# A change to a kernel

A Trainium2 kernel in raw Bass. Each change is traced through the code before it is run; then its result is given, and at the end why.

## The inputs

From the reference program:

~~~python
D_MODEL = 1024
BATCH = 1
SEQ = 512
DEPTH = 2
DEC_BATCH = 8
DEC_SEQ = 1
PAST_LEN = 1024
PAGE_SIZE = 128
HEAD_DIM = 64
ROT_DIM = HEAD_DIM // 4
ROPE_THETA = 500000.0
ATTN_SCALE = HEAD_DIM ** -0.5
A_HEADS = 12
A_KV_HEADS = 4
IDX_HEADS = 8
IDX_DIM = 64
IDX_SCALE = (IDX_HEADS * IDX_DIM) ** -0.5
TOPK_MAX = 256
B_GROUPS = ((128, 1), (512, 4), (2048, 16))
B_HEADS = 4
MEM_LEN = 256
MEM_HEADS = 4
D_FF = 2816
EPS = 1e-6
Q_BLOCK = 128
N_A = (DEPTH + 1) // 2
N_B = DEPTH // 2
A_IN = (A_HEADS + 2 * A_KV_HEADS + MEM_HEADS) * HEAD_DIM + IDX_HEADS * IDX_DIM + IDX_DIM + IDX_HEADS
A_OUT = (A_HEADS + MEM_HEADS) * HEAD_DIM
B_IN = (len(B_GROUPS) * 3 * B_HEADS + MEM_HEADS) * HEAD_DIM
B_OUT = (B_HEADS + MEM_HEADS) * HEAD_DIM
kernel_name = 'dsa_dilated_hybrid_decoder_step'
~~~

The reference program's inputs, by name, type and shape:

~~~text
x_prompt: float32 [1, 512, 1024]
x_sample: float32 [8, 1, 1024]
cache_kv_a: float32 [1, 80, 128, 2, 4, 64]
cache_kidx_a: float32 [1, 80, 128, 64]
state_kv_b1: float32 [1, 8, 128, 2, 4, 64]
state_kv_b2: float32 [1, 8, 512, 2, 4, 64]
state_kv_b3: float32 [1, 8, 1024, 2, 4, 64]
cache_mem_kv: float32 [2, 8, 256, 2, 4, 64]
page_table: int32 [8, 8]
mem_prompt: float32 [1, 256, 1024]
ffn_norm: float32 [2, 2, 1024]
w_ffn_in: float32 [2, 2, 1024, 5632]
w_ffn_out: float32 [2, 2, 2816, 1024]
mix_norm: float32 [2, 1024]
mem_norm: float32 [2, 1024]
w_mem_kv: float32 [2, 1024, 512]
w_in_a: float32 [1, 1024, 2120]
w_out_a: float32 [1, 1024, 1024]
w_in_b: float32 [1, 1024, 2560]
w_out_b: float32 [1, 512, 1024]
final_norm: float32 [1024]
~~~

## The kernel

This version passes the check below. Parts that the changes do not touch are left out, as marked.

~~~python
from contextlib import ExitStack
import concourse.bass as bass
from concourse import mybir
F32 = mybir.dt.float32
F32R = mybir.dt.float32r
I32 = mybir.dt.int32
ALU = mybir.AluOpType
ACT = mybir.ActivationFunctionType
AX_X = mybir.AxisListType.X
P = 128
D = 1024
KT = D // P
SEQ, NSAMP = 512, 8
T = SEQ + NSAMP
# ... lines 15 to 20 left out
MEM = 256
# ... lines 22 to 29 left out
CH = 2048
# ... lines 31 to 50 left out
    for what, kind, layer in (("key", "idx", 0), ("key", "mem", 0), ("key", "a", 0), ("value", "mem", 0),
                              ("value", "a", 0), ("key", "mem", 1), ("key", "b", 1), ("value", "mem", 1),
                              ("value", "b", 1)):
# ... lines 54 to 69 left out
def pairs_mem(first_out):
    return [dict(kind="mem", blk=blk, tile=tile, cols=MEM, kv=2 * tile, out=first_out + tile)
# ... lines 72 to 74 left out
def build(nc, ins, outs):
    plan, n_chunks = chunk_plan()
    with ExitStack() as ctx:
        def sb(name, shape, dt=F32):
            return ctx.enter_context(nc.sbuf_tensor(name, shape, dt))
        def sem(name):
            return ctx.enter_context(nc.semaphore(name))
        arena_at = (nc.sbuf_base + 31) // 32 * 32
        arena = sb("arena", [P, (2 * KT + 24) * T + 4 * CH])
        def placed(name, shape, dt, at):
            return nc.alloc_sbuf_tensor_at(name, shape, dt, offset=arena_at + 4 * at)
        y = sb("y", [P, KT, T])
        X_AT, ACT_AT, W_AT = 0, 2 * KT * T, (2 * KT + 24) * T
        xh = placed("xh", [P, KT, T], F32R, X_AT)
        xl = placed("xl", [P, KT, T], F32R, X_AT + KT * T)
        acth = placed("acth", [P, 12, T], F32R, ACT_AT)
        actl = placed("actl", [P, 12, T], F32R, ACT_AT + 12 * T)
        raw = sb("raw", [P, 2, CH])
        wh = placed("wh", [P, 2, CH], F32R, W_AT)
        wl = placed("wl", [P, 2, CH], F32R, W_AT + 2 * CH)
        tg = sb("tg", [P, 2, T])
        tu = sb("tu", [P, 2, T])
# ... lines 97 to 100 left out
        memk = sb("memk", [P, 2, 2, MEM])
        memv = sb("memv", [P, 2, 2, MEM])
        gains = sb("gains", [P, 9, KT])
        cosf = sb("cosf", [P, T])
        sinf = sb("sinf", [P, T])
        ident = sb("ident", [P, P])
        ones = sb("ones", [P, P])
        causal = sb("causal", [P, P])
        small = sb("small", [P, 64 + 64 + 96 + 8 + 32])
# ... lines 110 to 126 left out
        ring = sb("ring", [P, 2, CH])
        ring_w = placed("ring_w", [P, 4, CH], F32, W_AT)
        pages = sb("pages", [1, NSAMP * NPAGE], I32)
        epsb = sb("epsb", [P, 1])
        e8, selm, offb = small[0:8, 0:64], small[0:64, 64:72], small[0:32, 232:256]
# ... lines 132 to 134 left out
        tiles = placed("tiles", [P, 16, T], F32, ACT_AT)
        VALUES_AT = ACT_AT + 16 * T
        a_tiles = [tiles[:, i, :] for i in range(16)]
        a_v = placed("a_v", [P, NBLK, 256], F32, VALUES_AT)
        a_vs = placed("a_vs", [8, 256], F32, VALUES_AT + 3584)
        a_maskb = placed("a_maskb", [P, 1152], F32, VALUES_AT + 1280)
        a_sc = placed("a_sc", [P, 1152], F32, VALUES_AT + 2432)
        b_tiles = a_tiles[:14]
        b_v = placed("b_v", [P, 3, NBLK, 256], F32, VALUES_AT)
        b_vs = placed("b_vs", [8, 3, 256], F32, VALUES_AT + 3072)
# ... lines 145 to 147 left out
        pbuf = placed("pbuf", [P, 2 * KT * T], F32, X_AT)
        ptb = placed("ptb", [P, 2, 512], F32, X_AT + 3072)
        oinv = tg[:, :, 2 * P:3 * P]
        diag = tg[:, :, 0:2 * P].rearrange("p s (h q) -> p s h q", h=2)
        ot = placed("ot", [P, KT, T], F32, X_AT + KT * T)
# ... lines 153 to 156 left out
        qa = qblk[:, 0:512]
        arow, mrow = work, tu[:, 0, 0:MEM]
        arowt = qblk[:, 512:1536].rearrange("p (i r) -> p i r", r=P)
        mrowt = tu[:, 1, 0:256].rearrange("p (i r) -> p i r", r=P)
        arown = grp[0:NSAMP, :]
        rows_out = work[:, 0:1024].rearrange("p (n c) -> p n c", c=256)
        OUT_AT = [96, 0]
        mraw = placed("mraw", [P, KT, MEM], F32, ACT_AT)
        mh = [placed("mh0", [P, KT, MEM], F32R, ACT_AT + 2048),
# ... lines 166 to 172 stand in the diff
        ps = ctx.enter_context(nc.psum_tensor("ps", [P, 8, 512], F32))
        psf = ps[:, :, :].rearrange("p b c -> p (b c)")
        def halves(x):
# ... lines 176 to 182 stand in the diff
        w_head = sem("w_head"); w_rest = sem("w_rest"); w_used = sem("w_used")
        x_head = sem("x_head"); x_rest = sem("x_rest"); sq_ready = sem("sq_ready"); ssum_done = sem("ssum_done")
        rms_ready = sem("rms_ready"); rms_read = sem("rms_read"); tok_read = sem("tok_read")
        rstd_ready = sem("rstd_ready"); rtok_ready = sem("rtok_ready")
        gate_ready = sem("gate_ready"); up_ready = sem("up_ready")
        silu_ready = sem("silu_ready"); hid_ready = sem("hid_ready")
        act_head = sem("act_head"); act_rest = sem("act_rest"); y_added = sem("y_added")
        m_head = sem("m_head"); m_rest = sem("m_rest"); m_sq = sem("m_sq"); m_sum = sem("m_sum")
        m_rms = sem("m_rms"); m_sqrt = sem("m_sqrt"); m_rstd = sem("m_rstd"); m_first = sem("m_first")
        mkv_done = sem("mkv_done")
        t_ready = sem("t_ready"); raw_ready = sem("raw_ready"); swapped = [sem("swapped0"), sem("swapped1")]; swap_zeroed = sem("swap_zeroed")
        sin_ready = sem("sin_ready"); cos_ready = sem("cos_ready"); roped = sem("roped")
        v_ready = sem("v_ready"); v_done = sem("v_done"); out_first = sem("out_first")
        iw_ready = sem("iw_ready"); iw_done = sem("iw_done")
        ix_ready = sem("ix_ready"); ix_relu = sem("ix_relu"); ix_added = sem("ix_added")
        chain_done = sem("chain_done"); mask_ready = sem("mask_ready")
        sought = sem("sought"); sample_masked = sem("sample_masked")
        rows_scored = sem("rows_scored"); rows_masked = sem("rows_masked"); rows_exp = sem("rows_exp")
        rows_turned = sem("rows_turned"); rows_copied = sem("rows_copied"); rows_inverse = sem("rows_inverse")
        rows_back = sem("rows_back"); rows_stored = sem("rows_stored")
        six_relu = sem("six_relu"); six_sum = sem("six_sum"); six_done = sem("six_done")
        q_zeroed = sem("q_zeroed"); q_placed = sem("q_placed")
        r_loaded = [sem(f"r_loaded{i}") for i in range(SLOTS)]
        r_used = sem("r_used")
        s_ready = sem("s_ready"); s_masked = sem("s_masked"); nmax_ready = sem("nmax_ready")
        exp_ready = sem("exp_ready"); den_ready = sem("den_ready"); p_ready = sem("p_ready")
        pt_ready = sem("pt_ready"); pt_copied = sem("pt_copied"); pv_done = sem("pv_done"); o_stored = sem("o_stored")
        o_ready = sem("o_ready"); o_scale = sem("o_scale")
        ot_head = sem("ot_head"); ot_rest = sem("ot_rest")
        v_moved = sem("v_moved")
        bmask_loaded = [sem("bmask_loaded0"), sem("bmask_loaded1")]
        out_written = sem("out_written"); fin_ready = sem("fin_ready"); copied = sem("copied")
# ... lines 215 to 263 left out
        def slot(i):
            return ring[:, i, :] if i < 2 else ring_w[:, i - 2, :]
# ... lines 266 to 290 left out
        def page_number(eng, at, src):
            return eng.value_load(pages[0:1, at:at + 1], min_val=0, max_val=ins[src].shape[0] - 1)
        def page_numbers(eng, it):
            return [page_number(eng, it["first"] * NPAGE + k, "kpool") for k in range(NPAGE)]
        def load_pages(eng, it, numbers):
            src = "kpool" if it["what"] == "key" else "vpool"
            for k, page in enumerate(numbers):
                eng.dma_start(slot(it["slot"])[:, k * 256:(k + 1) * 256],
                              ins[src][bass.ds(page, 1)].rearrange("a p c -> (a p) c")).then_inc(r_loaded[it["slot"]], 16)
# ... lines 300 to 309 stand in the diff
            for t, src in ((cosf, "cos"), (sinf, "sin"), (causal, "causal")):
                sp.dma_start(t[:, :], ins[src]).then_inc(rope_loaded, 16)
            sp.dma_start(pages[:, :], ins["pages"]).then_inc(pages_loaded, 16)
            def load(n, src):
                sp.wait_ge(w_head, n - 1)
                sp.wait_ge(w_rest, n - 1)
                sp.dma_start(raw[:, n % 2, 0:src.shape[1]], src).then_inc(w_loaded[n % 2], 16)
            def load_loop(n0, src, first, count, cols):
                with sp.Fori(0, count // 2) as i:
                    for b in range(2):
                        sp.wait_ge(w_head, 2 * i + (n0 + b - 1))
                        sp.wait_ge(w_rest, 2 * i + (n0 + b - 1))
                        sp.dma_start(raw[:, (n0 + b) % 2, 0:cols],
                                     src[bass.ds(2 * i + (first + b), 1)].rearrange("a p c -> (a p) c"))\
                            .then_inc(w_loaded[(n0 + b) % 2], 16)
            def ffn_loads(f):
                n = plan[f"ffn{f}"]
                for h in range(2):
                    count = HALF_TILES[h]
                    load_loop(n, ins["w_ffn_in"], f * FT + h * HALF_TILES[0], count, CH)
                    if f == 0:
                        for m in range(KT):
                            load(n + count + m, ins[f"w_ffn_out{h}"][m])
                            index_pages(h * KT + m)
                    else:
                        load_loop(n + count, ins[f"w_ffn_out{h}"], f * KT, KT, count * P)
                    n += count + KT
            def swaps(M, i):
                for t in (2 * i - 4, 2 * i - 3):
# ... lines 339 to 341 left out
                    sp.wait_ge(raw_ready, M["tile0"] + t + 1)
                    sp.wait_ge(swap_zeroed, M["layer"] + 1)
                    if k >= 2:
                        sp.wait_ge(roped, k - 1)
                    for h in (0, HD):
                        for to, at in ((h, h + HD // 8), (h + HD // 8, h)):
                            sp.dma_start(tu[to:to + HD // 8, k % 2, :], M["tiles"][t][at:at + HD // 8, :])\
                              .then_inc(swapped[k % 2], 16)
            kept = {}
            def ring_loads(kind, what, layer):
                for it in items:
                    if (it["kind"], it["what"], it["layer"]) != (kind, what, layer):
                        continue
                    if kind == "a":
                        numbers = kept[it["first"]] if it["first"] in kept else page_numbers(sp, it)
                    if it["after"] is not None:
                        sp.wait_ge(r_used, it["after"] + 1)
                    if it["slot"] >= 2:
                        sp.wait_ge(w_used, mixers[layer]["out_chunk"])
                    if kind == "a":
                        load_pages(sp, it, numbers)
                    else:
                        src = ins[f"{kind}_{what}"] if kind == "b" else ins[f"mem_{what}"][layer]
                        sp.dma_start(slot(it["slot"])[:, 0:src.shape[2]], src[it["first"] // ITEMS[kind][0]])\
                            .then_inc(r_loaded[it["slot"]], 16)
            def index_pages(part):
                b, k0 = part // 2, part % 2 * (NPAGE // 2)
                numbers = [page_number(sp, b * NPAGE + k0 + k, "kidx") for k in range(NPAGE // 2)]
                for k, page in enumerate(numbers):
                    at = (b % 4 // 2 * NPAGE + k0 + k) * P
                    sp.dma_start(ring[64 * (b % 2):64 * (b % 2) + 64, b // 4, at:at + P],
                                 ins["kidx"][bass.ds(page, 1)].rearrange("a p c -> (a p) c")).then_inc(r_loaded[b // 4], 16)
            load(2, ins["w_mem"][2])
            load(3, ins["w_mem"][3])
            sp.wait_ge(pages_loaded, 16)
            ffn_loads(0)
            for i in range(9):
                load(plan["in_a"] + i, ins["w_in_a"][i])
                swaps(mixers[0], i)
            for i in range(2):
                load(plan["out_a"] + i, ins["w_out_a"][i])
            ring_loads("mem", "key", 0)
            for it in items_of("a", "key", 0)[0:KEPT]:
                kept[it["first"]] = page_numbers(sp, it)
# ... lines 386 to 388 left out
            load(plan["out_a"] + 2, ins["w_out_a"][2])
            load(plan["out_a"] + 3, ins["w_out_a"][3])
# ... lines 391 to 393 left out
            for i in range(10):
                load(plan["in_b"] + i, ins["w_in_b"][i])
                swaps(mixers[1], i)
            for i in range(2):
                load(plan["out_b"] + i, ins["w_out_b"][i])
            def values_moved(g):
                for blk in range(NBLK):
                    sp.wait_ge(v_done, mixers[1]["v0"] + 5 * g + blk + 1)
                    for r in range(4):
                        sp.dma_start(b_v[32 * blk:32 * blk + 32, g, r, :], b_nat[g][r:P:4, blk, :]).then_inc(v_moved, 16)
            values_moved(1)
            for r in range(2):
                sp.dma_start(b_mask[r], ins["mask_b"][r]).then_inc(bmask_loaded[r], 16)
# ... lines 407 to 411 left out
            for r in range(2, 4):
                sp.wait_ge(s_masked, 2 * (first_b + 2 * (r - 1)))
                sp.dma_start(b_mask[r % 2], ins["mask_b"][r]).then_inc(bmask_loaded[r % 2], 16)
            ffn_loads(3)
            for m in range(KT):
                sp.wait_ge(fin_ready, m + 1)
                sp.dma_start(outs["y"][:, m, :], y[:, m, :]).then_inc(out_written, 16)
            sp.wait_ge(out_written, 16 * (2 + 4 + 3 + KT))
            sp.wait_ge(copied, 16 * 3 * NSAMP)
        @block.tensor
        def _(pe):
# ... lines 423 to 425 left out
            def product(out, heads, rests, xheads, xrests, nk, before=None):
                for kt in range(nk):
                    if before is not None:
                        before(kt)
                    for i, (w, x) in enumerate(((heads, xheads), (heads, xrests), (rests, xheads))):
                        for o, moving in zip(out, x(kt)):
                            mm = pe.matmul(o, w(kt), moving, start=(kt == 0 and i == 0),
                                           stop=(kt == nk - 1 and i == 2))
                return mm
            def by_halves(buf):
                return lambda kt: [buf[:, kt, h * TH:(h + 1) * TH] for h in range(2)]
            def tile_of(buf, slot, t, width=2):
                return lambda kt: buf[:, slot, (kt * width + t) * P:(kt * width + t + 1) * P]
            def two_banks(b):
                return [ps[:, b + h, 0:TH] for h in range(2)]
            def rms(norm, bank, tok_bank=None):
                pe.wait_ge(ssum_done, KT * (norm + 1))
                for h in range(2):
                    mm = pe.matmul(ps[:, bank + h, 0:TH], ones[:, :], ssum[:, h * TH:(h + 1) * TH], start=True, stop=True)
                if tok_bank is not None:
                    for g in range(2):
                        for tb in range(5 - g):
                            cols, c = tokens(tb, g), rtok_col(tb, g)
                            mm = pe.matmul(ps[0:(NSAMP if tb == 4 else P), tok_bank, c:c + 1], ssum[:, cols],
                                           ones[:, 0:1], start=True, stop=True)
                mm.then_inc(rms_ready, 1)
# ... lines 452 to 458 stand in the diff
                                       stop=True)
                    mm.then_inc(m_rms, 1)
                for layer in range(2):
                    def m_ready(kt, layer=layer):
                        pe.wait_ge(m_head, KT * layer + kt + 1)
                        pe.wait_ge(m_rest, KT * layer + kt + 1)
                    for part in range(2):
                        n = 2 * layer + part
# ... lines 467 to 485 stand in the diff
            def ffn(f):
                n, g, acc, norm = plan[f"ffn{f}"], FT * f, FFN_ACC[f], FFN_NORM[f]
                for h in range(2):
                    count = HALF_TILES[h]
                    def in_chunk(n_, slot, s, gates=None):
                        chunk_ready(n_)
                        for t in range(2):
                            mm = product(two_banks(4 * s + 2 * t), tile_of(wh, slot, t), tile_of(wl, slot, t),
                                         by_halves(xh), by_halves(xl), KT, gates if t == 0 else None)
# ... lines 495 to 499 left out
                    def x_ready(kt):
                        pe.wait_ge(x_head, KT * norm + kt + 1)
# ... lines 502 to 519 left out
                    def out_chunk(n_, slot, b, gates=None):
                        chunk_ready(n_)
                        product(two_banks(4 * b), tile_of(wh, slot, 0, 1), tile_of(wl, slot, 0, 1), by_halves(acth),
# ... lines 523 to 536 left out
            def tiles_in(M, first, last):
                norm, T0 = M["norm"], M["tile0"]
                def x_ready(kt):
                    pe.wait_ge(x_head, KT * norm + kt + 1)
                    pe.wait_ge(x_rest, KT * norm + kt + 1)
                for t in range(first, last):
                    if t < last:
# ... lines 544 to 553 left out
                        mm = product(two_banks(2 * (t % 3)), tile_of(wh, n % 2, t % 2), tile_of(wl, n % 2, t % 2),
                                     by_halves(xh), by_halves(xl), KT, x_ready if t == 0 else None)
                        if M["layer"] == 0 and 0 <= t - SEEK_TILE < len(SHIFTS):
                            pe.wait_ge(sought, t - SEEK_TILE + 1)
                            mm = pe.matmul(ps[:, 2 * (t % 3), SEEK_COL:SEEK_COL + 1], grp[:, :], passed, start=True,
# ... lines 559 to 565 left out
            def values_in(M):
                pe.wait_ge(raw_ready, M["tile0"] + M["ntiles"])
                for i, (g, tb) in enumerate(M["v_units"]):
# ... lines 569 to 575 left out
                    product([ps[0:rows, 2 * (i % 3), 0:256]], lambda kt: xh[:, kt, tokens(tb, 0)],
                            lambda kt: xl[:, kt, tokens(tb, 0)], lambda kt: [wh[:, n % 2, kt * 256:(kt + 1) * 256]],
                            lambda kt: [wl[:, n % 2, kt * 256:(kt + 1) * 256]], KT).then_inc(done, 1)
# ... lines 579 to 658 left out
            def rows_step(what):
# ... lines 660 to 695 left out
                else:
                    pe.wait_ge(rows_copied, 2)
                    pe.transpose(scored[0:NSAMP, 0:P], arow[:, PAST:COLS_A], ident[:, :]).then_inc(rows_turned, 1)
# ... lines 699 to 708 left out
            def rows_step_b(what):
# ... lines 710 to 738 left out
                elif what == "turn_mem_b":
                    pe.wait_ge(rows_exp, 3)
                    for i in range(2):
                        mm = pe.transpose(turned[:, i * P:(i + 1) * P], mrow[:, i * P:(i + 1) * P], ident[:, :])
                    mm.then_inc(rows_turned, 1)
                else:
                    pe.wait_ge(rows_exp, 4)
                    pe.wait_ge(rows_copied, 4)
                    for i, w in enumerate(KEYS_B):
                        pe.transpose(scored[0:w, i * P:(i + 1) * P], brow[:, i * P:i * P + w], ident[:, :])
                    for i in range(3):
                        at = sum(KEYS_B) + NSAMP * i
                        mm = pe.transpose(turned[0:NSAMP, i * P:(i + 1) * P], brow[:, at:at + NSAMP], ident[:, :])
# ... lines 752 to 783 left out
            def rows_finish():
                for n in range(4):
                    for p in range(2):
                        at = 1024 * (1 - n // 2) + 512 * p + 240 * (n % 2)
                        mm = pe.transpose(psf[:, at:at + P], rows_out[:, n, p * P:(p + 1) * P], ident[:, :])
                mm.then_inc(rows_back, 1)
            def indexer():
                pe.wait_ge(raw_ready, 6)
                pe.wait_ge(roped, 5)
                for tb in range(NBLK):
                    mm = pe.transpose(ps[:, 4, tb * 8:tb * 8 + 8], a_tiles[5][0:8, tb * P:(tb + 1) * P], ident[0:8, 0:8])
                mm = pe.matmul(ps[0:64, 5, 0:8], e8, a_tiles[5][0:8, SEQ:T], start=True, stop=True)
                mm.then_inc(iw_ready, 1)
                k = 0
                for blk in range(1, NBLK):
                    for h in range(8):
# ... lines 800 to 802 left out
                        pe.matmul(ps[:, k % 4, 0:(blk + 1) * P], a_tiles[h // 2][rows, blk * P:(blk + 1) * P],
# ... lines 804 to 808 left out
                for pair in range(NSAMP // 2):
# ... lines 810 to 812 left out
                    for j, keys in enumerate((slot(it["slot"])[:, o:o + 512], slot(it["slot"])[:, o + 512:o + PAST],
                                              a_tiles[4][:, SEQ:T])):
                        mm = pe.matmul(ps[0:64, j, 0:keys.shape[1]], stat, keys, start=(pair == 0), stop=(pair == 3))
# ... lines 816 to 818 left out
                for j, (at, w) in enumerate(((0, 512), (512, 512), (PAST, NSAMP))):
                    mm = pe.matmul(ps[:, 4 + j, 0:w], iws[:, :], work[0:64, at:at + w], start=True, stop=True)
                mm.then_inc(six_sum, 1)
                pe.wait_ge(six_done, 3)
            def tiles_out(M):
# ... lines 824 to 826 left out
                    pe.wait_ge(ot_rest, M["ot0"] + kt + 1)
                pe.wait_ge(rows_stored, M["layer"] + 1)
                for m in range(KT):
                    n = M["out_chunk"] + m // per
                    if m % per == 0:
                        chunk_ready(n)
                    if m >= 2:
                        pe.wait_ge(y_added, acc + m - 1)
                    done, _ = out_done(M, m)
# ... lines 836 to 842 stand in the diff
            pe.wait_ge(rope_loaded, 16 * 3)
            tiles_in(A, 0, 6)
            indexer()
            tiles_in(A, 6, 16)
            values_in(A)
            attend(0, pairs[0])
            rows_finish()
            tiles_out(A)
            ffn(1)
# ... lines 852 to 863 left out
        def _(act):
            def split(n, i=None):
                more = 0 if i is None else i
                act.wait_ge(w_loaded[n % 2], 16 * more + 16 * (n // 2 + 1))
                if n >= 2:
                    act.wait_ge(w_used, 2 * more + (n - 1))
                act.activation(wh[:, n % 2, :], raw[:, n % 2, :], ACT.Copy).then_inc(w_head, 1)
            copies = [0]
            def copy_state(count):
                for _ in range(count):
# ... lines 874 to 876 left out
                    act.dma_start(outs[f"state{which}"][b], ins[f"state{which}"][b]).then_inc(copied, 16)
                    copies[0] += 1
            def prepare(norm, m, acc=None, i=None, last=False):
                at = m if i is None else 2 * i + m
                more = 0 if i is None else 2 * i
                if acc is not None:
                    act.wait_ge(y_added, more + (acc + m + 1))
                if norm > 0 or m >= 2:
                    act.wait_ge(ssum_done, more + (KT * norm + m - 1))
                tile = y[:, m, :] if i is None else y[:, bass.ds(at, 1), :].rearrange("p a t -> p (a t)")
                act.activation(tu[:, m % 2, :], tile, ACT.Square).then_inc(sq_ready, 1)
                if not last:
                    gain = gains[:, norm, m:m + 1] if i is None else gains[:, norm, bass.ds(at, 1)]
                    to = xh[:, m, :] if i is None else xh[:, bass.ds(at, 1), :].rearrange("p a t -> p (a t)")
                    act.activation(to, tile, ACT.Identity, scale=gain).then_inc(x_head, 1)
            def root(norm, bank, tok_bank=None):
                act.wait_ge(rms_ready, norm + 1)
                act.activation(halves(rstd[:, :]), bank2(bank), ACT.Sqrt, bias=epsb[:, 0:1], scale=1.0 / D)\
                   .then_inc(rms_read, 1)
                if tok_bank is not None:
                    for r, cols in ((P, slice(0, 4)), (NSAMP, slice(4, 5)), (P, slice(5, 9))):
                        a = act.activation(rtok[0:r, cols], ps[0:r, tok_bank, cols], ACT.Sqrt, bias=epsb[0:r, 0:1],
                                           scale=1.0 / D)
                    a.then_inc(tok_read, 1)
            def memory_keys_values():
                def heads(layer):
# ... lines 903 to 927 stand in the diff
            def ffn(f):
                n, g, acc, norm = plan[f"ffn{f}"], FT * f, FFN_ACC[f], FFN_NORM[f]
                for h in range(2):
                    count = HALF_TILES[h]
                    def in_tile(b, i):
                        act.wait_ge(gate_ready, 2 * i + (g + b + 1))
                        act.activation(tg[:, b, :], tg[:, b, :], ACT.Silu).then_inc(silu_ready, 1)
                        act.wait_ge(hid_ready, 2 * i + (g + b + 1))
                        act.activation(acth[:, bass.ds(2 * i + b, 1), :].rearrange("p a t -> p (a t)"), tg[:, b, :],
                                       ACT.Copy).then_inc(act_head, 1)
                        split(n + b + 2, i)
# ... lines 939 to 947 left out
                    if h == 0:
                        with act.Fori(0, KT // 2) as i:
                            for b in range(2):
                                split(n + b + 2, i)
                    elif f < 3:
                        with act.Fori(0, KT // 2) as i:
                            for b in range(2):
                                prepare(norm_after(f), b, acc, i)
                                split(n + b + 2, i)
                    else:
                        for m in range(KT):
                            prepare(6, m, acc, last=True)
                            if m < KT - 2:
                                split(n + m + 2)
                    n += KT
                    acc += KT
            def tiles_in(M, first, last):
                for t in range(first, last):
                    if t == 0:
                        root(M["norm"], 6, 4)
                    if t % 2 == 1 and M["chunk"] + t // 2 + 2 < M["out_chunk"]:
                        split(M["chunk"] + t // 2 + 2)
            def values_in(M):
                for i, (g, tb) in enumerate(M["v_units"]):
# ... lines 972 to 977 left out
                    act.activation(to, ps[0:rows, 2 * (i % 3), 0:256], ACT.Copy, scale=rtok[0:rows, col:col + 1])\
                       .then_inc(v_done, 1)
                    if tb == 4 and M["chunk"] + M["ntiles"] // 2 + g + 2 < M["out_chunk"]:
                        split(M["chunk"] + M["ntiles"] // 2 + g + 2)
# ... lines 982 to 988 left out
                for to, src in stores:
                    act.dma_start(to, src).then_inc(out_written, 16)
            def exponent(q):
                act.wait_ge(nmax_ready, q["u"] + 1)
                for h in range(2):
                    p, col = pbuf[:, q["p_at"][h]:q["p_at"][h] + q["cols"]], 2 * (q["u"] % 4) + h
                    act.activation(p, p, ACT.Exp, bias=stats[:, 1, col:col + 1], scale=SCALE,
                                   accum_out=stats[:, 2, col:col + 1]).then_inc(exp_ready, 1)
            def copy_turned(q):
                for g, tiles_of in q["groups"]:
# ... lines 999 to 1002 left out
                    act.activation(ptb[:, g % 2, 0:w], ps[:, 4 + g % 2, 0:w], ACT.Copy).then_inc(pt_copied, 1)
# ... lines 1004 to 1028 left out
            def rows_step(k):
# ... lines 1030 to 1046 left out
                elif k == 19:
                    act.wait_ge(rows_turned, 3)
                    act.activation(arown[:, :], ps[0:NSAMP, 2, 0:P], ACT.Copy).then_inc(rows_copied, 1)
# ... lines 1050 to 1072 left out
            def weight_head(layer, c):
                n = mixers[layer]["out_chunk"] + c
                act.wait_ge(r_used, last_in_place(layer, n) + 1)
                split(n)
            def rows_step_b(k):
                if k == 2:
                    act.wait_ge(rows_masked, 3)
                    act.activation(mrow[:, :], mrow[:, :], ACT.Exp, bias=rs[:, 2:3], scale=SCALE, accum_out=rs[:, 3:4])\
# ... lines 1081 to 1085 left out
                elif k == 5:
                    act.wait_ge(rows_masked, 4)
                    act.activation(brow, brow, ACT.Exp, bias=rs[:, 6:7], scale=SCALE, accum_out=rs[:, 7:8])\
# ... lines 1089 to 1095 left out
            def tiles_out(M):
                for m in range(KT):
                    prepare(M["norm"] + 1, m, M["acc"])
                    if (m + 1) % out_tiles_per_chunk(M) == 0:
                        split(M["out_chunk"] + m // out_tiles_per_chunk(M) + 2)
# ... lines 1101 to 1127 left out
        def _(dve):
            def split(n, i=None):
                more = 0 if i is None else 2 * i
                dve.wait_ge(w_head, more + (n + 1))
                dve.tensor_tensor(wl[:, n % 2, :], raw[:, n % 2, :], wh[:, n % 2, :].bitcast(F32), ALU.subtract)\
                   .then_inc(w_rest, 1)
            def prepare(norm, m, i=None):
                more = 0 if i is None else 2 * i
                dve.wait_ge(x_head, more + (KT * norm + m + 1))
                if i is None:
                    tile, gain, head, rest = y[:, m, :], gains[:, norm, m:m + 1], xh[:, m, :], xl[:, m, :]
                else:
                    at = bass.ds(2 * i + m, 1)
                    tile, head, rest = (v[:, at, :].rearrange("p a t -> p (a t)") for v in (y, xh, xl))
                    gain = gains[:, norm, at]
                dve.scalar_tensor_tensor(rest, tile, gain, head.bitcast(F32), ALU.mult, ALU.subtract)\
                   .then_inc(x_rest, 1)
# ... lines 1145 to 1152 left out
            def add_out(scale, m, acc, done, count, i=None):
# ... lines 1154 to 1158 left out
                dve.scalar_tensor_tensor(halves(tile), bank2(4 * (m % 2)), scale, halves(tile), ALU.mult, ALU.add)\
                   .then_inc(y_added, 1)
            def memory_keys_values():
                dve.memset(ones[:, :], 1.0).then_inc(ones_set, 1)
                def rests(layer):
                    for kt in range(KT):
                        dve.wait_ge(m_head, KT * layer + kt + 1)
                        dve.scalar_tensor_tensor(ml[layer][:, kt, :], mraw[:, kt, :], gains[:, 7 + layer, kt:kt + 1],
                                                 mh[layer][:, kt, :].bitcast(F32), ALU.mult, ALU.subtract)\
                           .then_inc(m_rest, 1)
                def take(n):
# ... lines 1170 to 1206 stand in the diff
                    count = HALF_TILES[h]
                    def in_tile(b, i, first=False):
                        more = 2 * i
                        dve.wait_ge(w_used, more + (n + b + 1))
                        if not first:
                            dve.wait_ge(act_rest, more + (g + b - 1))
                            dve.wait_ge(hid_ready, more + (g + b - 1))
                        dve.tensor_tensor(halves(tg[:, b, :]), bank2(4 * b), halves(rstd[:, :]), ALU.mult)\
                           .then_inc(gate_ready, 1)
                        dve.tensor_tensor(halves(tu[:, b, :]), bank2(4 * b + 2), halves(rstd[:, :]), ALU.mult)\
# ... lines 1217 to 1219 left out
                        dve.tensor_tensor(tg[:, b, :], tg[:, b, :], tu[:, b, :], ALU.mult).then_inc(hid_ready, 1)
                        split(n + b + 2, i)
# ... lines 1222 to 1233 left out
                    if h == 0 or f < 3:
                        def out_tile(b, i):
                            add_out(0.5, b, acc, w_used, n + b + 1, i)
                            if h == 1:
                                prepare([1, 3, 4][f], b, i)
                            split(n + b + 2, i)
# ... lines 1240 to 1245 left out
                    else:
                        for m in range(KT):
                            add_out(0.5, m, acc, w_used, n + m + 1)
                            if m < KT - 2:
                                split(n + m + 2)
                    n += KT
                    acc += KT
            def tiles_in(M, first, last):
                def rotated(t):
                    k = M["rope0"] + M["roped"].index(t)
                    dve.wait_ge(swapped[k % 2], 64 * (k // 2 + 1))
                    dve.tensor_tensor(tu[:, k % 2, :], tu[:, k % 2, :], sinf[:, :], ALU.mult).then_inc(sin_ready, 1)
                for t in range(first, last + 1):
# ... lines 1259 to 1261 left out
                    if t < last:
                        done, count = tile_done(M, t)
                        dve.wait_ge(done, count)
                        if M["layer"] == 0 and 0 <= t - SEEK_TILE < len(SHIFTS):
                            seek_digit(t - SEEK_TILE, ps[:, 2 * (t % 3), SEEK_COL:SEEK_COL + 1])
# ... lines 1267 to 1275 left out
                    if t < last and t % 2 == 1 and M["chunk"] + t // 2 + 2 < M["out_chunk"]:
                        split(M["chunk"] + t // 2 + 2)
                    if M["layer"] == 0 and t > 6:
                        search_steps(2)
            def values_in(M):
                for i, (g, tb) in enumerate(M["v_units"]):
                    if tb == 4 and M["chunk"] + M["ntiles"] // 2 + g + 2 < M["out_chunk"]:
                        split(M["chunk"] + M["ntiles"] // 2 + g + 2)
# ... lines 1284 to 1293 left out
            def place_block(k):
# ... lines 1295 to 1304 left out
                else:
                    to = qmem if kind == "mem" else qblk
                    for t in range(2 if kind == "mem" else 6):
                        src = (a_tiles[mixers[layer]["mem_q"] + t]) if kind == "mem" else b_tiles[t]
                        for half, parts in enumerate((lo, hi)):
                            dve.tensor_copy(spread(to, parts, t * NSAMP * ROWS_4 + 2 * (t % 2) + half, ROWS_4 + 4),
                                            src[parts, SEQ:T]).then_inc(q_placed, 1)
            def attend(us, extra=None, step=None):
                def masked(q):
# ... lines 1314 to 1329 left out
                    for h in range(2):
                        out = pbuf[:, q["p_at"][h]:q["p_at"][h] + w]
                        src = psf[:, q["s_at"][h]:q["s_at"][h] + w]
                        most = stats[:, 0, col + h:col + h + 1]
                        if q["kind"] == "mem":
                            dve.tensor_scalar(out, src, 1.0, TAKEN, ALU.mult, ALU.max, accum_out=most).then_inc(s_masked, 1)
                        else:
                            dve.tensor_tensor_reduce(out, src, mask, 1.0, NEG, ALU.add, ALU.max, most).then_inc(s_masked, 1)
# ... lines 1338 to 1463 left out
            def chain(ins):
                ins.then_inc(chain_done, 1)
# ... lines 1466 to 1535 left out
            def select(which):
# ... lines 1537 to 1550 left out
                if which < 4:
                    dve.tensor_scalar(out, out, -1.0, -NEG, ALU.add, ALU.mult).then_inc(mask_ready, 1)
# ... lines 1553 to 1570 left out
            def indexer():
# ... lines 1572 to 1585 left out
                for blk in range(1, NBLK):
                    sc = a_sc[:, SC0[blk]:SC0[blk] + (blk + 1) * P]
                    for h in range(8):
# ... lines 1589 to 1592 left out
                        else:
                            dve.wait_ge(ix_added, k)
                            dve.scalar_tensor_tensor(sc, r, w, sc, ALU.mult, ALU.add).then_inc(ix_added, 1)
# ... lines 1596 to 1601 left out
                dve.tensor_tensor_reduce(tk[:, 1, 0:8], ps[:, 6, 0:8], mine[:, :], 1.0, 0.0, ALU.mult, ALU.add,
# ... lines 1603 to 1611 left out
            def tiles_out(M):
                nk = M["out_kt"]
                for m in range(KT):
# ... lines 1615 to 1618 left out
                    prepare(M["norm"] + 1, m)
                    if (m + 1) % out_tiles_per_chunk(M) == 0:
                        split(M["out_chunk"] + m // out_tiles_per_chunk(M) + 2)
# ... lines 1622 to 1625 left out
            dve.wait_ge(rope_loaded, 16 * 3)
# ... lines 1627 to 1634 left out
            split(A["out_chunk"] + 1)
# ... lines 1636 to 1646 left out
            split(B["out_chunk"] + 1)
# ... lines 1648 to 1651 left out
            for m in range(KT):
                dve.scalar_tensor_tensor(y[:, m, :], y[:, m, :], gains[:, 6, m:m + 1], rstd[:, :], ALU.mult, ALU.mult)\
                   .then_inc(fin_ready, 1)
        @block.gpsimd
        def _(pool):
            def zero(k, buf):
                pool.memset(buf[:, :], 0.0).then_inc(q_zeroed, 1)
            def sum_squares(norm, first, last, i=None):
                for m in range(first, last):
                    more = 0 if i is None else 2 * i
                    pool.wait_ge(sq_ready, more + (KT * norm + m + 1))
                    if m == 0 and i is None:
                        pool.tensor_copy(ssum[:, :], tu[:, 0, :]).then_inc(ssum_done, 1)
                    else:
                        pool.wait_ge(ssum_done, more + (KT * norm + m))
                        pool.tensor_tensor(ssum[:, :], ssum[:, :], tu[:, m % 2, :], ALU.add).then_inc(ssum_done, 1)
# ... lines 1668 to 1682 left out
            def ropes(M):
                pool.wait_ge(ssum_done, KT * (M["norm"] + 1))
                pool.memset(tu[:, :, :], 0.0).then_inc(swap_zeroed, 1)
                for j, t in enumerate(M["roped"]):
# ... lines 1687 to 1690 left out
                    pool.wait_ge(cos_ready, k + 1)
                    pool.wait_ge(sin_ready, k + 1)
                    pool.tensor_tensor(tile, tile, tu[:, k % 2, :], ALU.add).then_inc(roped, 1)
            def diagonals(us):
                for q in us:
                    u = q["u"]
                    pool.wait_ge(den_ready, u + 1)
                    if u >= 2:
                        pool.wait_ge(o_ready, u - 1)
                    for h in range(2):
# ... lines 1701 to 1707 stand in the diff
            pool.wait_ge(rms_ready, 2)
            zero("idx", qmem)
            pool.wait_ge(rope_loaded, 16 * 3)
            ropes(A)
            pool.wait_ge(r_used, 2)
            zero("mem_a", qmem)
            diagonals(pairs[0])
            sum_squares(2, 0, KT)
            ffn(1)
# ... lines 1717 to 1724 left out
def kernel(x_prompt, x_sample, cache_kv_a, cache_kidx_a, state_kv_b1, state_kv_b2, state_kv_b3, cache_mem_kv,
# ... lines 1726 to 1743 left out
    a["gains"] = np.ascontiguousarray(np.stack([np.asarray(g).reshape(KT, P) for g in norms]).transpose(2, 0, 1))
# ... lines 1745 to 1802 left out
    a["cos"], a["sin"], a["rot"], a["ident"] = cos, sin, rot, np.eye(P, dtype=f32)
    a["eps"] = np.full((P, 1), EPS, f32)
    a["causal"] = np.where(np.arange(P)[None, :] <= np.arange(P)[:, None], 0.0, NEG).astype(f32)
    small = np.zeros((P, 264), f32)
    for b in range(NSAMP):
        small[0:8, b * 8:b * 8 + 8] = np.eye(8)
# ... lines 1809 to 1829 left out
    ins = {k: nc.dram_tensor(f"in_{k}", v.shape, mybir.dt.from_np(v.dtype), kind="ExternalInput").ap() for k, v in a.items()}
# ... lines 1831 to 1853 left out
~~~

## The check

Each version is built for the chip and then run in the instruction-level simulator with its race detector on. The run must end, and the outputs must be finite and agree with the reference within bounds. A version can fail by a data race, a semaphore race, a deadlock, NaN or inf, wrong values, a read of memory that it has not written, or a refusal by the build. The simulator fills memory that was never written with NaN and refuses most reads of bytes that still belong to an earlier tile.

## Change 1, to the kernel above

~~~diff
--- before.py
+++ after.py
@@ -166,7 +166,7 @@
               placed("mh1", [P, KT, MEM], F32R, ACT_AT + 8720)]
         ml = [placed("ml0", [P, KT, MEM], F32R, ACT_AT + 4096),
               placed("ml1", [P, KT, MEM], F32R, ACT_AT + 6144)]
-        msq = placed("msq", [P, KT, MEM], F32, ACT_AT + 6144)
+        msq = ring[:, 0, 0:KT * MEM].rearrange("p (k t) -> p k t", k=KT)
         msum = placed("msum", [P, MEM], F32, ACT_AT + 8192)
         mrstd = placed("mrstd", [P, MEM], F32, ACT_AT + 8448)
         mrtok = placed("mrtok", [P, 2], F32, ACT_AT + 8704)
@@ -176,7 +176,7 @@
             return x.rearrange("p (h t) -> p h t", h=2)
         def bank2(b):
             return ps[:, b:b + 2, 0:TH]
-        const_loaded = sem("const_loaded"); rope_loaded = sem("rope_loaded")
+        const_loaded = sem("const_loaded"); gains_loaded = sem("gains_loaded"); rope_loaded = sem("rope_loaded")
         y_loaded = sem("y_loaded"); mem_loaded = sem("mem_loaded")
         pages_loaded = sem("pages_loaded"); ones_set = sem("ones_set")
         w_loaded = [sem("w_loaded0"), sem("w_loaded1")]
@@ -300,10 +300,10 @@
         block = ctx.enter_context(nc.Block())
         @block.sync
         def _(sp):
+            sp.dma_start(gains[:, :, :], ins["gains"]).then_inc(gains_loaded, 16)
             sp.dma_start(raw[:, 0, :], ins["w_mem"][0]).then_inc(w_loaded[0], 16)
             sp.dma_start(mraw[:, :, :], ins["mem_x"]).then_inc(mem_loaded, 16)
-            for t, src in ((gains[:, :, :], "gains"), (ident[:, :], "ident"), (small[:, :], "small"),
-                           (epsb[:, :], "eps")):
+            for t, src in ((epsb[:, :], "eps"), (ident[:, :], "ident"), (small[:, :], "small")):
                 sp.dma_start(t, ins[src]).then_inc(const_loaded, 16)
             sp.dma_start(raw[:, 1, :], ins["w_mem"][1]).then_inc(w_loaded[1], 16)
             sp.dma_start(y[:, :, :], ins["x"]).then_inc(y_loaded, 16)
@@ -452,7 +452,7 @@
             def memory_keys_values():
                 def memory_rms():
                     pe.wait_ge(ones_set, 1)
-                    pe.wait_ge(m_sum, 1)
+                    pe.wait_ge(m_sum, KT - 1)
                     pe.matmul(ps[:, 6, 0:MEM], ones[:, :], msum[:, :], start=True, stop=True)
                     for tb in range(2):
                         mm = pe.matmul(ps[:, 7, tb:tb + 1], msum[:, tb * P:(tb + 1) * P], ones[:, 0:1], start=True,
@@ -467,19 +467,20 @@
                         chunk_ready(n)
                         for t in range(2):
                             unit = 2 * n + t
-                            if unit >= 4:
-                                pe.wait_ge(mkv_done, unit - 3)
+                            if unit == 6:
+                                pe.wait_ge(m_sqrt, 2)
                             if part == 0:
-                                mm = product([ps[:, unit % 4, 0:MEM]], tile_of(wh, n % 2, t), tile_of(wl, n % 2, t),
+                                mm = product([ps[:, unit, 0:MEM]], tile_of(wh, n % 2, t), tile_of(wl, n % 2, t),
                                              lambda kt: [mh[layer][:, kt, :]], lambda kt: [ml[layer][:, kt, :]], KT,
                                              m_ready if t == 0 else None)
                             else:
-                                mm = product([ps[:, unit % 4, 0:MEM]], lambda kt: mh[layer][:, kt, t * P:(t + 1) * P],
+                                mm = product([ps[:, unit, 0:MEM]],
+                                             lambda kt: mh[layer][:, kt, t * P:(t + 1) * P],
                                              lambda kt: ml[layer][:, kt, t * P:(t + 1) * P],
                                              lambda kt: [wh[:, n % 2, kt * 256:(kt + 1) * 256]],
                                              lambda kt: [wl[:, n % 2, kt * 256:(kt + 1) * 256]], KT)
                             mm.then_inc(w_used if t else m_first, 1)
-                            if unit == 0:
+                            if unit == 3:
                                 memory_rms()
                 pe.wait_ge(mkv_done, 8)
                 pe.wait_ge(m_sqrt, 2)
@@ -836,7 +837,7 @@
                     product(two_banks(4 * (m % 2)), tile_of(wh, n % 2, m % per, per), tile_of(wl, n % 2, m % per, per),
                             by_halves(acth), by_halves(actl), nk, o_split if m == 0 else None)\
                         .then_inc(done, 1)
-            pe.wait_ge(const_loaded, 16 * 4)
+            pe.wait_ge(const_loaded, 16 * 3)
             memory_keys_values()
             ffn(0)
             A, B = mixers
@@ -903,25 +904,38 @@
                     for kt in range(KT):
                         act.activation(mh[layer][:, kt, :], mraw[:, kt, :], ACT.Identity,
                                        scale=gains[:, 7 + layer, kt:kt + 1]).then_inc(m_head, 1)
+                def x_head_of(m):
+                    act.activation(xh[:, m, :], y[:, m, :], ACT.Identity, scale=gains[:, 0, m:m + 1]).then_inc(x_head, 1)
+                def x_square(m):
+                    if m >= 2:
+                        act.wait_ge(ssum_done, m - 1)
+                    act.activation(tu[:, m % 2, :], y[:, m, :], ACT.Square).then_inc(sq_ready, 1)
                 split(0)
                 act.wait_ge(mem_loaded, 16)
-                act.wait_ge(const_loaded, 64)
+                act.wait_ge(gains_loaded, 16)
                 heads(0)
+                split(1)
                 act.activation(msq[:, :, :], mraw[:, :, :], ACT.Square).then_inc(m_sq, 1)
-                split(1)
                 heads(1)
+                split(2)
+                act.wait_ge(y_loaded, 16)
+                for m in range(2):
+                    x_head_of(m)
+                split(3)
+                act.wait_ge(const_loaded, 48)
                 act.wait_ge(m_rms, 1)
                 act.activation(mrstd[:, :], ps[:, 6, 0:MEM], ACT.Sqrt, bias=epsb[:, 0:1], scale=1.0 / D).then_inc(m_sqrt, 1)
                 act.activation(mrtok[:, :], ps[:, 7, 0:2], ACT.Sqrt, bias=epsb[:, 0:1], scale=1.0 / D).then_inc(m_sqrt, 1)
-                split(2)
-                act.wait_ge(y_loaded, 16)
-                for m in range(4):
-                    prepare(0, m)
-                split(3)
-                for m in range(4, KT):
-                    prepare(0, m)
+                for m in range(2):
+                    x_square(m)
+                for m in range(2, KT):
+                    x_head_of(m)
                 split(4)
+                for m in range(2, 5):
+                    x_square(m)
                 split(5)
+                for m in range(5, KT):
+                    x_square(m)
                 act.wait_ge(mkv_done, 8)
                 act.dma_start(outs["memk"], memk[:, :, :, :]).then_inc(out_written, 16)
                 act.dma_start(outs["memv"], memv[:, :, :, :]).then_inc(out_written, 16)
@@ -1170,37 +1184,35 @@
                     layer, part = n // 2, n % 2
                     for t in range(2):
                         dve.wait_ge(w_used if t else m_first, n + 1)
-                        bank = ps[:, (2 * n + t) % 4, 0:MEM]
+                        bank = ps[:, 2 * n + t, 0:MEM]
                         if part == 0:
                             dve.tensor_tensor(memk[:, layer, t, :], bank, mrstd[:, :], ALU.mult).then_inc(mkv_done, 1)
                         else:
                             dve.tensor_scalar(memv[:, layer, t, :], bank, mrtok[:, t:t + 1], None, ALU.mult)\
                                .then_inc(mkv_done, 1)
                 split(0)
-                dve.wait_ge(const_loaded, 16 * 4)
+                dve.wait_ge(gains_loaded, 16)
                 dve.wait_ge(mem_loaded, 16)
                 rests(0)
-                dve.wait_ge(m_sq, 1)
-                dve.tensor_reduce(msum[:, :], msq[:, :, :].rearrange("p k t -> p t k"), AX_X, ALU.add).then_inc(m_sum, 1)
                 split(1)
-                dve.wait_ge(m_sum, 1)
                 rests(1)
+                split(2)
+                for m in range(2):
+                    prepare(0, m)
+                split(3)
                 dve.wait_ge(m_sqrt, 2)
                 dve.reciprocal(mrstd[:, :], mrstd[:, :]).then_inc(m_rstd, 1)
                 dve.reciprocal(mrtok[:, :], mrtok[:, :]).then_inc(m_rstd, 1)
                 dve.wait_ge(m_rstd, 2)
                 take(0)
-                split(2)
-                for m in range(4):
-                    prepare(0, m)
                 take(1)
-                split(3)
-                for m in range(4, KT):
-                    prepare(0, m)
                 take(2)
                 split(4)
                 take(3)
+                for m in range(2, KT):
+                    prepare(0, m)
                 split(5)
+                dve.wait_ge(const_loaded, 16 * 3)
             def ffn(f):
                 n, g, acc, norm = plan[f"ffn{f}"], FT * f, FFN_ACC[f], FFN_NORM[f]
                 for h in range(2):
@@ -1701,7 +1713,14 @@
                         col = 2 * (u % 4) + h
                         d = pool.tensor_scalar(diag[:, u % 2, h, :], ident[:, :], stats[:, 3, col:col + 1], None, ALU.mult)
                     d.then_inc(p_ready, 1)
+            def memory_sum():
+                pool.wait_ge(m_sq, 1)
+                pool.tensor_tensor(msum[:, :], msq[:, 0, :], msq[:, 1, :], ALU.add).then_inc(m_sum, 1)
+                for kt in range(2, KT):
+                    pool.wait_ge(m_sum, kt - 1)
+                    pool.tensor_tensor(msum[:, :], msum[:, :], msq[:, kt, :], ALU.add).then_inc(m_sum, 1)
             A, B = mixers
+            memory_sum()
             sum_squares(0, 0, KT)
             ffn(0)
             zero("a", qblk)
~~~

### Trace

1. Hunks in order.
   - `msq` moves from `ACT_AT + 6144` to `ring[:, 0, 0:KT * MEM]`.
   - A semaphore `gains_loaded` is added.
   - Sync loads `gains` first on its own semaphore, so `const_loaded` gets 3 increments of 16.
   - PE waits `m_sum` for `KT - 1`. Units use banks 0 to 7, unit 6 waits `m_sqrt` 2, and `memory_rms()` moves from after unit 0 to after unit 3.
   - The PE wait on `const_loaded` becomes 48.
   - ACT is reordered, and `prepare(0, m)` is split into `x_head_of` and `x_square`.
   - DVE loses the reduction and its `m_sq`/`m_sum` waits, uses the new banks, and is reordered.
   - Pool gains `memory_sum()` ahead of `sum_squares(0, 0, KT)`.

2. New `msq` shape. `KT * MEM` = 8·256 = 2048 = `CH`, so slot 0 of `ring` is filled exactly. `ring` is created before this line, and the view is a free-dimension split like `arowt`. No memory is added. The old place, 6144 to 8192, was exactly `ml1`, which is why `rests(1)` followed the `m_sum` wait. With `msq` gone, `ml1` shares nothing with `msum` (8192), `mrstd` (8448), `mrtok` (8704) or `mh1` (8720).

3. Can a page DMA overwrite `msq` while Pool reads it? The first printed writer of slot 0 is `index_pages(0)`, issued after `load(n + count + 0, ...)`. That load waits `w_head` for `n + count - 1`, with n at least 4. `w_head` 5 comes from `split(4)`, which ACT issues after `act.wait_ge(m_rms, 1)`. `m_rms` follows PE's wait for `m_sum` 7, and 7 is the last Pool add. The load's `w_head` wait closes the overwrite. Lines 110 to 126 are left out and are not used.

4. Pool sum. The first add puts `m_sum` at 1. Trip kt=2 waits 1 and gives 2; kt=5 waits 4 and gives 5; kt=7 waits 6 and gives 7. Every add that reads `msum` waits for its predecessor, which covers the Trainium skill's warning in "GPSIMD Engine Reference" that consecutive Pool instructions are no barrier. All operands are SBUF fp32. PE's `m_sum` 7 is therefore both reachable and final. `msq` is written by ACT's Square before `m_sq` 1, which Pool awaits.

5. Constants. `epsb`, `ident` and `small` give 48. The three printed waits are 48 on PE, ACT and DVE. ACT uses `epsb` only in the Sqrt after its 48 wait. `gains` is read by `heads` and `x_head_of` after `gains_loaded` 16, and by `rests` and `prepare` after DVE's own wait. A leftover wait for 64 would hang, but no printed line has one, and the opening lines of the Pool body show none.

6. PSUM. Units 0 to 5 take fresh banks 0 to 5. `memory_rms` writes banks 6 and 7 after unit 3. ACT's two Sqrts read banks 6 and 7 while PE may write 4 and 5, which are different banks. Could unit 6 overwrite the sums early, or share bank 6 with ACT? `pe.wait_ge(m_sqrt, 2)` stands before unit 6, and both Sqrt reads precede that value. Unit 7 follows the same wait. Bank 7's two rms matmuls are single start/stop products in separate columns, so a cleared bit costs nothing. The removed `mkv_done` wait guarded bank reuse, which no longer occurs inside the eight units. `pe.wait_ge(mkv_done, 8)` remains before `ffn(0)` reuses the banks.

7. Progress, first chunks.
   - ACT runs `split(0)`, `heads(0)` (`m_head` 8) and `split(1)` (`w_head` 2). DVE runs `split(0)`, `rests(0)` (`m_rest` 8) and `split(1)` (`w_rest` 2).
   - PE finishes unit 1, giving `w_used` 1. ACT's `split(2)` needs `w_used` 1 and the second load of slot 0. Sync's `load(2)` needs `w_head` and `w_rest` 1.
   - PE finishes unit 3, giving `w_used` 2 before `memory_rms` blocks. `split(3)` needs `w_used` 2, and `load(3)` needs `w_head` and `w_rest` 2.
   - Pool needs only `m_sq`, so `m_rms` arrives and ACT posts `m_sqrt` 2.

8. Progress, last chunks. DVE runs `rests(1)` (`m_rest` 16), `split(2)`, and prepares 0 and 1, for which ACT has posted `x_head` 2 before `split(3)`. It then runs `split(3)` (`w_rest` 4) before waiting on `m_sqrt`. `take(2)` needs `w_used` 3, from chunk 2 with `w_rest` 3. DVE's `split(4)` needs `w_head` 5; ACT needs `w_used` 3 for it. `take(3)` needs `w_used` 4: chunk 3 has `w_head` and `w_rest` 4 and `m_sqrt` 2. Prepares 2 to 7 need `x_head` 8, posted by ACT before `split(4)`. ACT's `split(5)` needs `w_used` 4 and the third load of slot 1, gated on `w_head` and `w_rest` 4. No cycle appears.

9. Does `x_square` block ACT? For m=2, `ssum_done` 1 comes from Pool's copy, which needs `sq_ready` 1, posted earlier. For m=4 it needs 3, from `sq_ready` 3 posted at m=2. For m=7 it needs 6, from `sq_ready` 6 posted at m=5. Those waits also protect `tu[:, m % 2, :]`, since `ssum_done` m-1 means Pool has read tile m-2. Totals stay at 8 for `x_head`, `sq_ready` and `x_rest`.

10. Weight buffers. DVE's `split(n)` overwrites `wl[:, n % 2]` after `w_head` n+1, which ACT posts only after `w_used` n-1, so PE has left chunk n-2. `raw` is reloaded only after both `w_head` and `w_rest` n-1. For n=5, `w_rest` 4 means `raw` slot 1 of chunk 3 is free.

11. In-place statistics. The reciprocals follow `m_sqrt` 2, and `take(0)` follows `m_rstd` 2. The same-engine read-after-write warned of in the Trainium skill's "VectorE: DVE Perf Modes" is thus covered by a semaphore. `take(1)` reads `mrtok` after that same wait.

12. Later reuse of the activation area. ACT waits `mkv_done` 8 before leaving this stage. By then PE has finished with `mh`, `ml` and `msum`, and DVE with `mraw` and `mrstd`. Later `acth` writes follow that wait on ACT. The left-out `actl` writer is not judged.

13. Values. The sum of eight squares is taken on Pool in fp32, at most a rounding-size difference. `tb` columns and scales are unaltered. Heads and rests use the same gain as before.

14. Weighing. No printed line yields a race, cycle, uninitialised read or illegal operand. The riskiest new access is Pool's read of `ring` slot 0 against page DMAs, ordered through `m_sum`, `m_rms` and `w_head`, with `act.wait_ge(m_rms, 1)` closing it. Next is bank 6/7 reuse, closed by `pe.wait_ge(m_sqrt, 2)`. The forecast is a pass, with the remaining risk in unseen lines.

Verdict before the run: it passes the check (chance of passing: 88 in 100).

### Result

The version passed the check.

## Why change 1 passed

A near version failed with a data race:

~~~text
RaceCondition: Single-core race (core 0)
WRITE(msq_71) without proper synchronization with prior op READ(wh_53) which is DVE instruction #2, but this WRITE is only synchronized with DVE instructions through #0.
Prior Instruction I-15292 : DVE TensorTensor wait:S[w_head]>=1 out=[dt.float32r@wl_54_set:[[4096, 128], [1, 2048]]] in=[dt.float32@raw_set:[[4096, 128], [1, 2048]], dt.float32@wh_53_set:[[4096, 128], [1, 2048]]] op=AluOpType.subtract  update:S[w_rest]++1
Current Instruction I-13608 : ACT Activation out=[dt.float32@msq_71_set:[[2048, 128], [1, 2048]]] in=[dt.float32@mraw_66_set:[[2048, 128], [1, 2048]], 0, 1, 0] func=ActivationFunctionType.Square  update:S[m_sq]++1
~~~

From that version to this one:

~~~diff
--- before.py
+++ after.py
@@ -167,5 +167,5 @@
         ml = [placed("ml0", [P, KT, MEM], F32R, ACT_AT + 4096),
               placed("ml1", [P, KT, MEM], F32R, ACT_AT + 6144)]
-        msq = placed("msq", [P, KT, MEM], F32, ACT_AT + 10768)
+        msq = ring[:, 0, 0:KT * MEM].rearrange("p (k t) -> p k t", k=KT)
         msum = placed("msum", [P, MEM], F32, ACT_AT + 8192)
         mrstd = placed("mrstd", [P, MEM], F32, ACT_AT + 8448)
@@ -468,10 +468,12 @@
                         for t in range(2):
                             unit = 2 * n + t
+                            if unit == 6:
+                                pe.wait_ge(m_sqrt, 2)
                             if part == 0:
-                                mm = product([ps[:, unit % 4, layer * MEM:(layer + 1) * MEM]], tile_of(wh, n % 2, t), tile_of(wl, n % 2, t),
+                                mm = product([ps[:, unit, 0:MEM]], tile_of(wh, n % 2, t), tile_of(wl, n % 2, t),
                                              lambda kt: [mh[layer][:, kt, :]], lambda kt: [ml[layer][:, kt, :]], KT,
                                              m_ready if t == 0 else None)
                             else:
-                                mm = product([ps[:, unit % 4, layer * MEM:(layer + 1) * MEM]],
+                                mm = product([ps[:, unit, 0:MEM]],
                                              lambda kt: mh[layer][:, kt, t * P:(t + 1) * P],
                                              lambda kt: ml[layer][:, kt, t * P:(t + 1) * P],
@@ -1183,5 +1185,5 @@
                     for t in range(2):
                         dve.wait_ge(w_used if t else m_first, n + 1)
-                        bank = ps[:, (2 * n + t) % 4, layer * MEM:(layer + 1) * MEM]
+                        bank = ps[:, 2 * n + t, 0:MEM]
                         if part == 0:
                             dve.tensor_tensor(memk[:, layer, t, :], bank, mrstd[:, :], ALU.mult).then_inc(mkv_done, 1)
~~~

The easiest place to break was the home of `msq`. Square now runs on ACT right after `split(1)`, and nothing makes it wait for DVE. The buffer must therefore share no bytes with anything in use.

The near version put it at `ACT_AT + 10768`, the end of `mh1` (8720 + 2048). The activation area is 24·520 = 12480 elements per partition, so 2048 more reach 12816. The last 336 lie in slot 0 of `wh`, which `W_AT` starts. The message names that pair: ACT's Square writes `msq_71`, while DVE's subtract in `split(0)`, I-15292, reads `wh_53`. That Square was synchronized with DVE only through #0, and the read is #2. The same bytes hold weights that PE needs, so likely the data would also be spoiled (not run).

The passing line is `msq = ring[:, 0, 0:KT * MEM].rearrange("p (k t) -> p k t", k=KT)`: the slice is exactly `CH` = 2048 wide and stays outside the arena. The same diff also changes the PSUM banks of the units, which the message does not name. The first printed later writer, `index_pages(0)`, comes after a load whose `w_head` wait needs `split(4)`. ACT reaches that after `act.wait_ge(m_rms, 1)`, and PE posts `m_rms` only after `pe.wait_ge(m_sum, KT - 1)`.

The deciding rule, that overlapping accesses of two engines, one of them a write, need an ordering, comes from the message; the overlap comes from the code's offsets.

On a chip. No chip run of this version is shown, and a pass in the simulator leaves that open.

The trace in hindsight. The forecast was right. Steps 2 and 3 decided it: `msq` fills ring slot 0 exactly, and its later overwrite is ordered through `m_sum`, `m_rms` and `w_head`. Step 2 did not say that the space after `mh1` would have been too short, which is what the near run shows. Step 3 also rests on the unprinted `HALF_TILES` and `plan`, step 5 on there being no further `const_loaded` wait in left-out lines, and step 12 left the `actl` writer open. The pass settles these for the simulator's check only.

To carry over. When a scratch buffer is moved within a hand-placed arena and its writer is issued earlier, add offset and length against the next region's start, then trace the order of every reader and later writer of the new bytes.
